# A change to a kernel

A Trainium2 kernel in raw Bass. Each change is traced through the code before it is run; then its result is given, and at the end why.

## The inputs

From the reference program:

~~~python
D_MODEL = 1024
BATCH = 1
SEQ = 128
DEPTH = 2
DEC_BATCH = 1
DEC_SEQ = 1024
PAST_LEN = 128
GRID_W = 64
N_EVEN = (DEPTH + 1) // 2
N_ODD = DEPTH // 2
EPS = 1e-6
W_A = D_MODEL
H_A = 8
BW_A = W_A // H_A
CONV_W = 4
LRU_C = 8.0
W_B = D_MODEL
G_B = 8
GW_B = W_B // G_B
IN_E = 2 * W_A + 2 * W_B
OUT_E = W_A + W_B
H_C = 8
DK_C = D_MODEL // H_C
DV_C = 2 * D_MODEL // H_C
QK_C = H_C * DK_C
W_C = H_C * DV_C
IN_O = 2 * QK_C + 3 * W_C + 4 * H_C
CHUNK = 128
kernel_name = 'hybrid_rglru_fourier_mlstm_step'
_drawn_inputs = setup_inputs
def setup_inputs(seed: int = 0) -> dict:
    key = jax.random.key(seed)
    ks = jax.random.split(key, 32)
    f32 = jnp.float32
    def nrm(k, shape, s):
        return jax.random.normal(k, shape, f32) * s
    u = jax.random.uniform(ks[0], (N_EVEN, 2, W_A), f32, 0.9, 0.999)
    a = u ** (1.0 / LRU_C)
    lru_lambda = jnp.log(a) - jnp.log1p(-a)
    b_if = jnp.concatenate([nrm(ks[1], (N_ODD, 2, 1, H_C), 0.1),
                            3.0 + 3.0 * jax.random.uniform(ks[2], (N_ODD, 2, 1, H_C), f32)], axis=2)
    return {
        'x_prompt': nrm(ks[3], (BATCH, SEQ, D_MODEL), 1.0),
        'x_sample': nrm(ks[4], (DEC_BATCH, DEC_SEQ, D_MODEL), 1.0),
        'c': nrm(ks[5], (DEC_BATCH, D_MODEL), 1.0),
        'state_lru': nrm(ks[6], (DEC_BATCH, N_EVEN, 2, W_A), 0.5),
        'state_mlstm_C': nrm(ks[7], (DEC_BATCH, N_ODD, 2, H_C, DK_C, DV_C), 0.05),
        'state_mlstm_n': nrm(ks[8], (DEC_BATCH, N_ODD, 2, H_C, DK_C), 0.5),
        'state_mlstm_m': jax.random.uniform(ks[9], (DEC_BATCH, N_ODD, 2, H_C), f32, 0.0, 2.0),
        'c_ctx': nrm(ks[10], (D_MODEL,), 1.0),
        'w_mod': nrm(ks[11], (DEPTH, D_MODEL, 3 * D_MODEL), 0.5 * D_MODEL ** -0.5),
        'b_mod': nrm(ks[12], (DEPTH, 3 * D_MODEL), 0.02),
        'g_pre': 1.0 + nrm(ks[13], (DEPTH, D_MODEL), 0.02),
        'g_post': 1.0 + nrm(ks[14], (DEPTH, D_MODEL), 0.02),
        'w_in_e': nrm(ks[15], (N_EVEN, D_MODEL, IN_E), D_MODEL ** -0.5),
        'conv_w': nrm(ks[16], (N_EVEN, CONV_W, W_A), CONV_W ** -0.5),
        'conv_b': nrm(ks[17], (N_EVEN, W_A), 0.02),
        'w_rg': nrm(ks[18], (N_EVEN, 2, H_A, BW_A, BW_A), BW_A ** -0.5),
        'b_rg': nrm(ks[19], (N_EVEN, 2, W_A), 0.02),
        'w_ig': nrm(ks[20], (N_EVEN, 2, H_A, BW_A, BW_A), BW_A ** -0.5),
        'b_ig': nrm(ks[21], (N_EVEN, 2, W_A), 0.02),
        'lru_lambda': lru_lambda,
        'w_four': nrm(ks[22], (N_EVEN, G_B, GW_B, GW_B), GW_B ** -0.5),
        'b_four': nrm(ks[23], (N_EVEN, W_B), 0.02),
        'w_out_e': nrm(ks[24], (N_EVEN, OUT_E, D_MODEL), OUT_E ** -0.5),
        'w_in_o': nrm(ks[25], (N_ODD, D_MODEL, IN_O), D_MODEL ** -0.5),
        'b_if': b_if,
        'w_out_o': nrm(ks[26], (N_ODD, W_C, D_MODEL), W_C ** -0.5),
    }
def setup_inputs(seed=0):
    import zlib
    import numpy as np
    out = dict(_drawn_inputs(seed))
    spreads = {}
    factors = {'state_mlstm_C': 8.0,
     'state_mlstm_n': 2.807,
     'state_mlstm_m': 4.761,
     'b_rg': 8.0,
     'b_ig': 6.779,
     'b_four': 6.792}
    for name, (base, spread) in spreads.items():
        noise = np.random.default_rng([zlib.crc32(name.encode()), seed]).standard_normal(out[name].shape)
        drawn = base * np.exp(spread * noise) if base else spread * noise
        out[name] = __import__('jax').numpy.asarray(drawn.astype(out[name].dtype))
    for name, factor in factors.items():
        out[name] = (out[name] * factor).astype(out[name].dtype)
    return out
~~~

## The kernel

This version passes the check below. Parts that the changes do not touch are left out, as marked.

~~~python
import numpy as np
import concourse.bass as bass
from concourse import mybir
F32, F32R = mybir.dt.float32, mybir.dt.float32r
ALU = mybir.AluOpType
ACT = mybir.ActivationFunctionType
ds = bass.ds
P = 128
D = 1024
KC = D // P
NCTX, NLAT = 128, 1024
T = NCTX + NLAT
NT = T // P
NJ, JW = 3, T // 3
H = 8
# ... lines 16 to 19 left out
LAT = NCTX + GAP
# ... lines 21 to 23 left out
    def __init__(self, eng, sem, base=0):
        self.eng, self.sem, self.base, self.n = eng, sem, base, 0
    def link(self, ins):
        ins.then_inc(self.sem, 1)
        self.n += 1
        self.eng.wait_ge(self.sem, self.base + self.n)
def build(nc, a, out):
    sem = nc.alloc_semaphore
    bottom = [(nc.sbuf_base + 31) // 32 * 32]
    def sb(name, shape, dt=F32, at=None):
        at = bottom if at is None else at
        t = nc.alloc_sbuf_tensor_at(name, list(shape), dt, offset=at[0])
        at[0] += (int(np.prod(shape[1:])) * 4 + 31) // 32 * 32
        assert at[0] <= nc.sbuf_usable_end, (name, at[0])
        return t
    h_at = bottom[0]
# ... lines 40 to 59 left out
    zone = bottom[0]
# ... lines 61 to 63 left out
    PS = nc.alloc_psum_tensor("psum_groups", [P, 2, 3, 512], F32)
    PX = nc.alloc_psum_tensor("psum_extra", [P, 2, 512], F32)
    y_dram = nc.dram_tensor("y_scratch", (16, P, T), F32).ap()
    x_dram = nc.dram_tensor("x_scratch", (T, D), F32).ap()
# ... lines 68 to 70 left out
    def w_load(sp, pair, slot, src):
        if not isinstance(pair, int) or pair >= 1:
            sp.wait_ge(w_lo, pair * 2 + slot - 1)
        sp.dma_start(WRAW[:, slot, :].rearrange("p (k n) -> p k n", k=src.shape[1]), src).then_inc(w_loaded[slot], 16)
# ... lines 75 to 82 left out
    def in_tile(w, col):
        return w.rearrange("(k p) n -> p k n", p=P)[:, :, ds(col, P)]
    def project(pe, pair, slot, group, hi, lo, k0=0, start=True, stop=True, ready=None, middle=None):
# ... lines 86 to 99 left out
    def project_group(pe, pair, slot, bank, g, hi, lo, k0=0, start=True, stop=True, ready=None, middle=None):
# ... lines 101 to 117 left out
    rows_in = [sem(f"x_rows_then_w_out_loaded_{k}") for k in range(KC)]
    normed, modulated, h_hi, h_lo = sem("x_normed"), sem("h_modulated"), sem("h_hi_ready"), sem("h_lo_ready")
    def modulate(eng, out, x, l, k, c):
        return eng.activation(out, x, ACT.Identity, scale=AM[:, l, k, c:c + 1], bias=SH[:, l, k, c:c + 1])
    mod_rest_ready, four_y_out, fourier_y_ready = sem("mod_rest_ready"), sem("fourier_y_stored"), sem("fourier_y_ready")
    mlstm_y_out, mlstm_evacuated, mlstm_turned_out = sem("y_stored"), sem("projection_evacuated"), sem("y_ready")
    mlstm_state_out = sem("context_state_stored")
    def setup_over(eng):
        eng.wait_ge(h_lo, KC)
    y_in = [[sem(f"{what}_loaded_{c}") for c in range(4)] for what in ("w_mod_then_y_tile_0", "y_tile_1")]
    Y_BASE = ((32, 16, 16, 16), (0, 0, 0, 0))
    yo_hi, yo_lo, y_used = sem("y_tile_hi_ready"), sem("y_tile_lo_ready"), sem("y_tile_used")
    wo_hi, wo_lo, first_lo = sem("w_out_hi_ready"), sem("w_out_lo_ready"), sem("first_operands_lo_ready")
# ... lines 131 to 135 left out
    diag_ready, x_turned = sem("x_rstd_diagonal_ready"), sem("x_turned_to_channels")
# ... lines 137 to 144 stand in the diff
    Y0LO = sb("y_tile_lo_0", [P, 2 * KC, P], F32R, at=stage_at)
    Y1HI = sb("y_tile_hi_1", [P, 2 * KC, P], F32R, at=stage_at)
    Y1RAW = sb("y_tile_raw_1", [P, 2 * KC, P], at=list(stage_at))
# ... lines 148 to 152 left out
    XR = sb("x_rows_residual", [P, 2, D], at=z)
    GAIN = sb("gain_rows_latent", [P, D], at=z)
    GAINC = [sb(f"gain_rows_context_{l}", [P, D], at=[(zone, h_at)[l] + 65536]) for l in range(2)]
# ... lines 156 to 203 stand in the diff
    def setup():
        XR = sb("x_rows", [P, NT, D], at=[h_at])
# ... lines 206 to 218 left out
        x_in = rows_in + [sem("x_loaded_8")]
# ... lines 220 to 229 left out
        def on_sync(sp):
# ... lines 231 to 332 left out
        def on_vector(dve):
# ... lines 334 to 362 left out
            for k in range(KC):
# ... lines 364 to 371 left out
                dve.tensor_tensor(HLO[:, k, :], TMP[:, k % 2, :], HHI[:, k, :].bitcast(F32), ALU.subtract).then_inc(h_lo, 1)
        return {"sync": on_sync, "gpsimd": on_gpsimd, "tensor": on_tensor, "scalar": on_scalar, "vector": on_vector}
# ... lines 374 to 386 stand in the diff
    mix_zone = [zone + scan_bytes]
# ... lines 388 to 409 left out
    S = sb("butterfly", [P, 2, 4, 2, P], at=mix_zone)
    M = sb("butterfly_mid", [P, 4, 2, P], at=mix_zone)
# ... lines 412 to 417 left out
    def lru():
# ... lines 419 to 426 left out
        A = sb("decay", [P, 2, TP], at=z)
# ... lines 428 to 434 left out
        y_ready, y_out = lru_y_ready, lru_y_out
        lam_steps, prm_ready = sem("lambda_abs_then_exp"), sem("lru_params_ready")
        scanned, summed, summed_ctx = sem("states_ready"), sem("states_added"), sem("context_y_ready")
# ... lines 438 to 685 left out
    def fourier():
# ... lines 687 to 692 left out
        y_out = four_y_out
        ua_out, ub_out, zb_out = (sem(s) for s in ("ua_ready", "ub_ready", "zb_ready"))
        y_ready = fourier_y_ready
# ... lines 696 to 698 left out
        def on_sync(sp):
            def w_mod_columns(q):
                if q:
                    sp.wait_ge(mod_part, q)
                src = a["w_mod"][0][:, 2 * D:3 * D] if q == 0 else a["w_mod"][1][:, (q - 1) * D:q * D]
# ... lines 704 to 718 left out
            for c in range(2):
                for n in range(2):
                    y_load(sp, 0, n, c)
            sp.wait_ge(y_out, 16 * 4)
            for n in range(2):
# ... lines 724 to 735 stand in the diff
                pool.dma_start(y_dram[ds(i + KC, 1)].rearrange("a p t -> p (a t)"), YT[:]).then_inc(y_out, 16)
            with pool.Fori(0, KC // 2 - 1) as m:
                for slot in range(2):
                    pool.wait_ge(cw_done, m * 2 + 1 + slot)
# ... lines 740 to 750 stand in the diff
            pe.wait_ge(table_in, 48)
# ... lines 752 to 849 left out
        def on_vector(dve):
# ... lines 851 to 887 left out
            def outputs(i, first):
                dve.wait_ge(f_done, i + 1)
                if first:
                    dve.wait_ge(lru_y_out, KC * 16)
                else:
                    dve.wait_ge(y_out, i * 16)
                b4 = B4[:, ds(i, 1)]
                by_k1 = "p (k2 k1) -> p k1 k2"
                dve.scalar_tensor_tensor(YT[:, 0:NCTX], PS[:, 1, 2, 0:P], b4, GZ[:, 0:NCTX], ALU.add, ALU.mult)
                ch.link(dve.scalar_tensor_tensor(
                    YT[:, NCTX:T].rearrange(by_k1, k1=8), PS[:, 1, 0:2, :].rearrange("p b (k n) -> p (b k) n", n=P), b4,
                    GZ[:, NCTX:T].rearrange(by_k1, k1=8), ALU.add, ALU.mult))
                dve.sem_inc(y_ready, 1)
# ... lines 901 to 913 left out
            for q in range(4):
                bias = BM[:, 0, 16:24] if q == 0 else BM[:, 1, 8 * q - 8:8 * q]
                src = PX[:, q // 2, q % 2 * 256:q % 2 * 256 + 256].rearrange("p (b j r) -> p j b r", b=2, j=4)[:, :, :, 0:2]
# ... lines 917 to 922 left out
            for l, at in ((0, 0), (1, 24)):
                ins = dve.tensor_tensor(GP[:, l], MD[:, at:at + 8, :], GN[:, 1, l, :].unsqueeze(2).to_broadcast([P, 8, 2]),
# ... lines 925 to 930 stand in the diff
        SEQ = 4 * KC
        def bank(n):
            return PS[:, 0, n % 3, :]
# ... lines 934 to 939 left out
        def out_half(t):
# ... lines 941 to 946 stand in the diff
                    sp.wait_ge(x_out, 16 * (NT * l + t - 1))
                    if l == 0:
                        sp.wait_ge(x_turned, t - 1)
                if l:
                    src = x_dram[t * P:(t + 1) * P, :]
                else:
                    src = a["x_prompt"][0] if t == 0 else a["x_sample"][0, (t - 1) * P:t * P, :]
                sp.dma_start(XR[:, t % 2, :], src).then_inc(mod_then_residual_in[t % 2], 16)
            def store_x(t):
                sp.wait_ge(x_pool, NT * l + t + 1)
                sp.wait_ge(x_ready, NT * l + t + 1)
                if l:
                    dst = out["y_prompt"][0] if t == 0 else out["y_sample"][0, (t - 1) * P:t * P, :]
                else:
                    dst = x_dram[t * P:(t + 1) * P, :]
# ... lines 962 to 968 stand in the diff
                    elif n + 2 == NS - 1:
                        sp.wait_ge(x_pool, NT * l + 2 * c + 1)
                        y_load(sp, l, n + 2, c)
# ... lines 972 to 984 left out
            if next_tiles:
                w_load(sp, *at_seq(SEQ + 2), next_tiles[2])
                w_load(sp, *at_seq(SEQ + 3), next_tiles[3])
# ... lines 988 to 1014 stand in the diff
                for c, dst in ((1, PX[:]), (0, PS[:, 1, 0:2, :])):
                    for k in range(KC):
                        ins = pe.matmul(dst[:, k // 4, k % 4 * P:(k % 4 + 1) * P],
                                        GP[:, l, k, c:c + 1].to_broadcast([P, P]), IDENT[:],
                                        start=True, stop=True, skip_group_check=True)
                    ins.then_inc(gain_rows, 1)
            def turn(t):
                pe.wait_ge(diag_ready, t + 1)
                for k in range(KC):
# ... lines 1024 to 1040 stand in the diff
                elif n >= NT + 3:
                    pe.wait_ge(scaled, 2 * (NT * l + t - 2))
# ... lines 1043 to 1053 stand in the diff
                def q_part(g):
                    return project_group(pe, *at_seq(SEQ + 1), PS[:, 0, g, 0:JW], g, h2hi, h2lo)
# ... lines 1056 to 1067 left out
        def on_scalar(act):
# ... lines 1069 to 1074 left out
            def second_half(t):
                used(act, l, NT + t, 3)
                act.wait_ge(*((x_ready, NT * l + t) if t else (half_out, NT * (l + 1))))
                act.activation(OUTB[:], bank(NT + t), ACT.Square, accum_out=SSB[:, t:t + 1]).then_inc(square_sum, 1)
# ... lines 1079 to 1081 left out
                act.activation(YSTD[:, t:t + 1], SSB[:, t:t + 1], ACT.Sqrt, scale=1.0 / D, bias=SSA[:, t:t + 1]).then_inc(y_std, 1)
            def square_x(t):
# ... lines 1084 to 1089 left out
                act.wait_ge(x_sum, t + 1)
                act.activation(XSTD[:, t:t + 1], SSX[:, t:t + 1], ACT.Sqrt, scale=1.0 / D, bias=EPSB[:]).then_inc(x_std, 1)
# ... lines 1092 to 1106 stand in the diff
            wo_split_hi(act, l, 1, 0)
            for c in range(4):
                y_split_hi(act, l, 3, c)
            for n in range(3, NS + 1):
                t = n - NT
                if t <= 0:
                    first_half(n - 1)
                    if n == 3:
# ... lines 1115 to 1118 left out
                        act.activation(GAIN[:].rearrange("p (b n) -> p b n", b=2), PS[:, 1, 0:2, :], ACT.Copy).then_inc(gain_ready, 1)
# ... lines 1120 to 1139 left out
        def on_vector(dve):
# ... lines 1141 to 1169 left out
                                      op).then_inc(h_arg, 1)
# ... lines 1171 to 1185 stand in the diff
            for n in range(3, NS + 1):
                t = n - NT
                if t <= 0:
                    for c in ((n - 2,) if n < 7 else (5, 6) if n == 7 else (7,) if n == 8 else ()):
                        wo_split_lo(dve, l, 1, c)
                    if t == 0:
                        dve.wait_ge(half_out, NT * (l + 1))
                        dve.tensor_scalar(SSA[:], SSA[:], 1.0 / D, EPS, ALU.mult, ALU.add).then_inc(mean_ready, 1)
# ... lines 1194 to 1208 left out
                if l == 0 and t >= 1:
# ... lines 1210 to 1216 stand in the diff
    QCOL, KCOL, VCOL, OCOL, ZCOL = 0, D, 2 * D, 4 * D, 6 * D
    SEQ0 = 33
    ROWS_N = 40
    rows_dram = nc.dram_tensor("gate_rows", (2, 2, H, T), F32).ap()
# ... lines 1221 to 1226 stand in the diff
        V0 = sb("v_rows_0", [P, NT, DV1], at=z)
# ... lines 1228 to 1231 left out
        GP_ROWS = sb("gate_products", [P, T], at=list(z))
# ... lines 1233 to 1243 left out
        BI, BF, M0 = (sb("row_" + n, [ROWS_N, 1], at=z) for n in ("b_i", "b_f", "m0"))
        MP, ME, DR, NM = (sb("chunk_" + n, [ROWS_N, NT], at=z) for n in ("m_before", "m_end", "decay", "m_new"))
# ... lines 1246 to 1255 left out
        IG, FG, E, S, S2, RST, M = (sb("rows_" + n, [ROWS_N, T], at=rows_z) for n in (
            "i", "f", "e", "s", "s2", "reset", "m"))
        WI, WK, B, DEL, A = IG, FG, E, S, RST
        parts = ((0, 0), (1, 32))
        small_in, rows_sb = sem("gate_small_loaded"), sem("gates_in_sbuf")
        cleared, moved, f_ready, exp_ready, args_ready, exps_ready, neg_ready = (sem(s) for s in (
            "rows_cleared", "rows_moved", "f_rows_ready", "exp_f_ready", "exponents_ready", "exponentials_ready",
            "max_rows_ready"))
# ... lines 1264 to 1268 left out
        KS_BANK = [BANK[2], BANK[3], BANK[4], BANK[0], BANK[1], BANK[2]]
        ROUNDS = [(0, 4), (4, 8), (8, 9)]
        mask_in, ones_ready = sem("causal_loaded"), sem("v_ones_ready")
        rows_in, carry_in, c_in = sem("max_rows_loaded"), sem("carry_rows_loaded"), sem("state_loaded")
        va_done, evacuated = sem("v_first_product"), mlstm_evacuated
        ks_done, ks_out = sem("k_and_scores_done"), sem("k_and_scores_evacuated")
        turned, post_out = sem("h_turned"), mlstm_turned_out
        y_out = mlstm_y_out
# ... lines 1277 to 1280 left out
        g_ready = sem("gate_ready")
        chain = sem("mlstm_dve_chain")
        def pair(j, n):
            if isinstance(j, int):
                return at_seq(SEQ0 + n if j == 0 else SEQ0 + 8 * j - 4 + n - (4 if j == H else 0))
            return j * 4 + (SEQ0 - 4 + n) // 2, (SEQ0 - 4 + n) % 2
        def jobs(j):
            return range(4) if isinstance(j, int) and j == 0 else range(4, 8) if isinstance(j, int) and j == H else range(8)
# ... lines 1289 to 1292 left out
        def tile_source(j, n):
            last = jobs(j)[-1]
            if n > last:
                return tile_source(j + 1, n - last - 1 + (4 if isinstance(j, int) and j == H - 1 else 0))
            if n in (2, 3):
                return v_tile(j, n - 2)
            if n < 2:
                return in_tile(w_o, j * P + (QCOL, KCOL)[n])
            return in_tile(w_o, j * DV + ((OCOL, ZCOL)[n % 2] + (n - 4) // 2 * P - DV))
        def run(eng, body, chained=None):
# ... lines 1303 to 1316 left out
        def on_sync(sp):
# ... lines 1318 to 1335 stand in the diff
                    for d in range(2):
# ... lines 1337 to 1340 left out
            def store_y(h):
                sp.wait_ge(post_out, h * 5 + 5)
                sp.dma_start(y_dram[ds(h * 2, 2)].rearrange("b p t -> p b t"),
                             G[:].rearrange("p (b t) -> p b t", b=2)).then_inc(y_out, 16)
            def load_weights_of(j, p, after=None, count=0):
                if after:
                    sp.wait_ge(after, count)
                sp.dma_start(DM[p][:], rows_dram[0, :, ds(j, 1)].rearrange("d h t -> (d h) t").partition_broadcast(P)
                             ).then_inc(rows_in, 16)
            def body(j, p, qkv, ml, post):
# ... lines 1351 to 1359 left out
                if ml:
                    sp.dma_start(QW[:], rows_dram[1, :, ds(h, 1)].rearrange("d h t -> (d h) t").partition_broadcast(P)
                                 ).then_inc(carry_in, 16)
                    with nc.allow_non_contiguous_dma("normalisers, one element per partition"):
                        for d in range(2):
                            sp.dma_start(C[:, d, 0:DV], a["state_mlstm_C"][0, 0, d, ds(h, 1)].rearrange("h k v -> k (h v)")
                                         ).then_inc(c_in, 16)
                            sp.dma_start(C[:, d, DV:DV1], a["state_mlstm_n"][0, 0, d, ds(h, 1)].rearrange("h k -> k h")
# ... lines 1368 to 1374 stand in the diff
                        store_y(h - 1)
                    if ml and n == max(first, 5):
# ... lines 1377 to 1394 stand in the diff
            for d, r in parts:
                pool.dma_start(rows_dram[0, d], M[r:r + H, :]).then_inc(m_stored, 16)
            with nc.allow_non_contiguous_dma("one element per partition"):
                for d, r in parts:
                    pool.dma_start(out["new_m"][0, 0, d].rearrange("(h o) -> h o", o=1), NM[r:r + H, 0:1]).then_inc(m_out, 16)
            pool.wait_ge(exps_ready, 4)
            for d, r in parts:
                pool.dma_start(rows_dram[1, d], WI[r:r + H, :]).then_inc(stored, 16)
                pool.dma_start(dec_dram[d], DR[r:r + H, :]).then_inc(stored, 16)
# ... lines 1404 to 1408 left out
        def on_tensor(pe):
# ... lines 1410 to 1472 left out
            def values(j, first, last, done, middle=None):
                for k in range(KC):
# ... lines 1475 to 1481 left out
                    for t in range(first, last):
                        n = t - first
                        dst = PS[:, 0, n // 2, n % 2 * DV:(n % 2 + 1) * DV]
# ... lines 1485 to 1492 left out
            def body(j, p, qkv, ml, post):
                h, q = j - 1, 1 - p
                def job(n, middle=None):
                    if n not in jobs(j) or isinstance(j, int) and j == 0 and n == 0:
                        return
                    if not isinstance(j, int) or j or n:
                        pe.wait_ge(evacuated, before(j, n))
                    if n == 2:
                        values(j, 0, 6, va_done, middle)
                    elif n == 3:
                        values(j, 6, 9, None)
                    else:
                        project(pe, *pair(j, n), 0, h2hi, h2lo, middle=middle)
                def steps(*some):
                    if ml:
                        for s in some:
                            step(h, q, s, post)
                def turn_before():
                    if post:
# ... lines 1512 to 1521 stand in the diff
                    job(2, turn_before)
                    steps(0)
                    job(3)
# ... lines 1525 to 1533 left out
                else:
                    job(4, turn_before)
                    steps(0)
                    job(5, lambda: steps(1))
                    steps(2)
# ... lines 1539 to 1545 stand in the diff
            group = PS[:, 0, :, 0:JW]
            rows = PS[:, 0].rearrange("p b (t n) -> p (b t) n", n=DV)
            def weights(j, p):
                act.wait_ge(d_args, j + 1)
                act.activation(DM[p][:], DM[p][:], ACT.Exp).then_inc(d_exp, 1)
            def body(j, p, qkv, ml, post):
# ... lines 1552 to 1563 stand in the diff
                    else:
                        projected(act, *pair(j, n))
# ... lines 1566 to 1573 left out
                    elif n in (4, 6):
                        if post or n == 6:
                            act.wait_ge(g_ready, j * 2 + ((n - 4) // 2 - 2))
                        ins = act.activation(by_bank(TO[:]), group, ACT.Tanh, scale=0.5)
                    else:
                        b = (n - 5) // 2
                        if b == 0 and post:
                            act.wait_ge(y_out, j * 16 - 16)
# ... lines 1582 to 1586 left out
                    if n == 0 and not ml:
                        act.wait_ge(f_ready, 1)
                        act.activation(E[:], FG[:], ACT.Abs).then_inc(f_abs, 1)
# ... lines 1590 to 1598 stand in the diff
            run(act, body)
        def on_vector(dve):
# ... lines 1601 to 1603 left out
            def forget_gates(between):
                dve.wait_ge(moved, 64)
                dve.wait_ge(small_in, 16 * 7)
                dve.tensor_scalar(FG[:], FG[:], BF[:, 0:1], None, ALU.add).then_inc(f_ready, 1)
                ch.link(dve.tensor_scalar(IG[:], IG[:], BI[:, 0:1], None, ALU.add))
                dve.wait_ge(f_ready, 1)
                dve.wait_ge(exp_ready, 1)
                log1p(dve, ch, E[:], S[:], S2[:], between)
                ch.link(dve.scalar_tensor_tensor(S[:], FG[:], 0.0, S[:], ALU.min, ALU.subtract))
                dve.tensor_tensor_scan(B[0:H, :], RST[0:H, :], S[0:H, :], 0.0, op0=ALU.mult, op1=ALU.add)
# ... lines 1614 to 1619 stand in the diff
                for t0, t1 in ((0, NCTX), (NCTX, T)):
                    for d, r in parts:
                        w = slice(t0, t1) if d == 0 else slice(t1 - 1, None if t0 == 0 else t0 - 1, -1)
                        first = 0.0 if t0 == 0 else M0[r:r + H, 0:1]
                        ins = dve.tensor_tensor_scan(M[r:r + H, w], DEL[r:r + H, w], A[r:r + H, w], first,
                                                     op0=ALU.add, op1=ALU.max)
                ch.link(ins)
                ch.link(dve.tensor_tensor(S2[:], B[:], M[:], ALU.add))
                dve.tensor_copy(MP[0:H, 1:2], M0[0:H, :])
                dve.tensor_copy(MP[32:40, 8:9], M0[32:40, :])
                dve.tensor_copy(MP[0:H, 2:9], S2[0:H, 255:T - 1:P])
                dve.tensor_copy(MP[32:40, 1:8], S2[32:40, 256::P])
                dve.tensor_copy(ME[0:H, :], M[0:H, P - 1::P])
                dve.tensor_copy(ME[32:40, :], M[32:40, 0::P])
                dve.tensor_copy(NM[0:H, 0:1], S2[0:H, P - 1:P])
                ch.link(dve.tensor_copy(NM[32:40, 0:1], S2[32:40, 0:1]))
                rows3 = "r (c n) -> r c n"
                spread = [ROWS_N, NT, P]
                dve.tensor_tensor(WI[:].rearrange(rows3, n=P), MP[:].unsqueeze(2).to_broadcast(spread),
                                  M[:].rearrange(rows3, n=P), ALU.subtract)
                dve.tensor_tensor(WK[:].rearrange(rows3, n=P), A[:].rearrange(rows3, n=P),
                                  ME[:].unsqueeze(2).to_broadcast(spread), ALU.subtract)
                ch.link(dve.tensor_tensor(DR[:], MP[:], ME[:], ALU.subtract))
                dve.sem_inc(args_ready, 1)
                ch.link(dve.tensor_scalar(M[:], M[:], -1.0, None, ALU.mult))
                dve.sem_inc(neg_ready, 1)
# ... lines 1646 to 1725 left out
            def gate(j, b):
# ... lines 1727 to 1729 left out
                dve.scalar_tensor_tensor(g, TO[:], 1.0, g, ALU.add, ALU.mult).then_inc(g_ready, 1)
            def body(j, p, qkv, ml, post):
                h, q = j - 1, 1 - p
                def split(n):
                    w_split_lo(dve, *pair(j, n))
                def steps(*some):
# ... lines 1736 to 1746 stand in the diff
                    weigh_k(h)
                    split(2)
# ... lines 1749 to 1766 left out
                else:
                    split(5)
                    weigh_k(h)
                    weigh_scores(h, q)
# ... lines 1771 to 1783 stand in the diff
                    self.before = ch.n
# ... lines 1785 to 1789 left out
                    ch.base, ch.n = 0, self.before + 2 * LINKS * (H // 2 - 2)
# ... lines 1791 to 1807 stand in the diff
            for phase in phases:
                phase["sync"](sp)
        @block.gpsimd
        def _(pool):
# ... lines 1812 to 1814 left out
        def _(pe):
# ... lines 1816 to 1818 left out
        def _(act):
# ... lines 1820 to 1822 left out
        def _(dve):
            for phase in phases:
                phase["vector"](dve)
def consts():
    b, k1, k2 = np.arange(P)[:, None, None], np.arange(8)[None, :, None], np.arange(P)[None, None, :]
# ... lines 1828 to 1854 left out
~~~

## The check

Each version is built for the chip and then run in the instruction-level simulator with its race detector on. The run must end, and the outputs must be finite and agree with the reference within bounds. A version can fail by a data race, a semaphore race, a deadlock, NaN or inf, wrong values, a read of memory that it has not written, or a refusal by the build. The simulator fills memory that was never written with NaN and refuses most reads of bytes that still belong to an earlier tile. The race detector takes semaphore waits and drains, with what follows from them, as order. Queue order serves between TensorE's matmuls and transposes, except in the row-tile case below; on another engine it does not order a compute instruction's write after an earlier compute instruction's read, whatever the distance. It also counts as data races, when nothing orders them, two engines on one PSUM bank and 32-partition quadrant, reads included; two matmuls from different row tiles of one tiling mode into one bank and quadrant; and two Pool instructions in which different Q7 cores both read or both write the same 16 partitions, the cores being counted from each operand's start partition. A wait on an engine's compute instruction covers its earlier compute instructions. Most reads of SBUF or PSUM bytes last written under another tensor's name are refused, padding included.

## Change 1, to the kernel above

~~~diff
--- before.py
+++ after.py
@@ -137,8 +137,18 @@
     h_arg, h2_hi, h2_lo = sem("h_in_psum"), sem("h2_hi_ready"), sem("h2_lo_ready")
     DH = D // 2
     NS = 2 * NT
-    WO = [sb(f"w_out_half_{b}", [P, KC, 2, 2 * DH], F32R, at=[(zone, h_at)[b]]) for b in range(2)]
-    WORAW = [sb(f"w_out_raw_{b}", [P, KC, 2, 2 * DH], at=[(zone, h_at)[b]]) for b in range(2)]
+    EARLY = 2
+    def wo_place(l, b, c):
+        if l and c < EARLY:
+            b = 1 - b
+        return (zone, h_at)[b] + c * 8 * D
+    WO = [[[sb(f"w_out_{l}_{b}_{c}", [P, 2, 2 * DH], F32R, at=[wo_place(l, b, c)]) for c in range(KC)]
+           for b in range(2)] for l in range(2)]
+    WORAW = [[[sb(f"w_out_raw_{l}_{b}_{c}", [P, 2 * DH], at=[wo_place(l, b, c) + 4 * D]) for c in range(KC)]
+              for b in range(2)] for l in range(2)]
+    first_at = [h_at + EARLY * 8 * D]
+    YF = sb("y_first", [P, 2, 2, 4, P], F32R, at=list(first_at))
+    YFRAW = sb("y_first_raw", [P, 2, 2, 4, P], at=first_at)
     Y0HI = [sb(f"y_tile_hi_0_{l}", [P, 2 * KC, P], F32R, at=[(h_at, zone)[l] + 65536]) for l in range(2)]
     stage_at = [h_at + 73728]
     Y0RAW = sb("y_tile_raw_0", [P, 2 * KC, P], at=list(stage_at))
@@ -156,48 +166,57 @@
     OUTB = sb("out_second_half", [P, DH], at=z)
     DIAG = sb("x_rstd_diagonal", [P, P], at=z)
     SSA, SSB, SSX, YSTD, XSTD = (sb("rows_" + n, [P, NT], at=z) for n in ("ssa", "ssb", "ssx", "ystd", "xstd"))
+    FIRST = [(0, 0), (1, 0), (0, 1), (1, 1), (2, 0), (2, 1), (0, 2), (1, 2), (2, 2), (0, 3), (1, 3), (2, 3)]
     def y_order(n, c):
-        return 2 * c + n if n < 2 else 4 * n + c
+        return FIRST.index((n, c)) if n < 3 else 4 * n + c
     def used(eng, l, n, c):
         eng.wait_ge(y_used, 4 * NS * l + y_order(n, c) + 1)
     def y_hi_at(l, n, c):
+        if l and n < 2 and c == 0:
+            return YF[:, n, 0]
         if n == NS - 1:
             return Y2[:, c, 0]
         return (Y1HI if n % 2 else Y0HI[l])[:, 4 * c:4 * c + 4, :]
     def y_lo_at(l, n, c):
+        if l and n < 2 and c == 0:
+            return YF[:, n, 1]
         if n == NS - 1:
             return Y2[:, c, 1]
         return (Y1LO if n % 2 else Y0LO)[:, 4 * c:4 * c + 4, :]
-    def y_raw_at(n, c):
+    def y_raw_at(l, n, c):
+        if l and n < 2 and c == 0:
+            return YFRAW[:, n, 1]
         if n == NS - 1:
             return Y2RAW[:, c, 1]
         return (Y1RAW if n % 2 else Y0RAW)[:, 4 * c:4 * c + 4, :]
     def y_load(sp, l, n, c):
         src = y_dram[4 * c:4 * c + 4].rearrange("k p t -> p k t")[:, :, n % NT * P:(n % NT + 1) * P]
-        sp.dma_start(y_raw_at(n, c), src).then_inc(y_in[n % 2][c], 16)
+        sp.dma_start(y_raw_at(l, n, c), src).then_inc(y_in[n % 2][c], 16)
     def y_split_hi(act, l, n, c):
         act.wait_ge(y_in[n % 2][c], Y_BASE[n % 2][c] + 16 * (NT * l + n // 2 + 1))
-        act.activation(y_hi_at(l, n, c), y_raw_at(n, c), ACT.Copy).then_inc(yo_hi, 1)
+        act.activation(y_hi_at(l, n, c), y_raw_at(l, n, c), ACT.Copy).then_inc(yo_hi, 1)
     def y_split_lo(eng, l, n, c):
         eng.wait_ge(yo_hi, 4 * NS * l + y_order(n, c) + 1)
-        first = n < 2 and c == 0
-        eng.tensor_tensor(y_lo_at(l, n, c), y_raw_at(n, c), y_hi_at(l, n, c).bitcast(F32), ALU.subtract
-                          ).then_inc(first_lo if first else yo_lo, 1)
+        eng.tensor_tensor(y_lo_at(l, n, c), y_raw_at(l, n, c), y_hi_at(l, n, c).bitcast(F32), ALU.subtract
+                          ).then_inc(yo_lo, 1)
     def y_split(eng, l, n, c):
-        eng.wait_ge(yo_lo, (4 * NS - 2) * l + y_order(n, c) - 1)
+        eng.wait_ge(yo_lo, 4 * NS * l + y_order(n, c) + 1)
     def wo_load(sp, l, b, c):
         src = (a["w_out_e"], a["w_out_o"])[l][0].rearrange("(k p) n -> p k n", p=P)[:, 2 * c:2 * c + 2, b * DH:(b + 1) * DH]
-        sp.dma_start(WORAW[b][:, c, 1].rearrange("p (k n) -> p k n", k=2), src).then_inc(rows_in[c], 16)
+        sp.dma_start(WORAW[l][b][c][:].rearrange("p (k n) -> p k n", k=2), src).then_inc(rows_in[c], 16)
     def wo_split_hi(act, l, b, c):
         act.wait_ge(rows_in[c], 16 * (2 * l + b + 2))
-        act.activation(WO[b][:, c, 0], WORAW[b][:, c, 1], ACT.Copy).then_inc(wo_hi, 1)
+        act.activation(WO[l][b][c][:, 0], WORAW[l][b][c][:], ACT.Copy).then_inc(wo_hi, 1)
     def wo_split_lo(eng, l, b, c):
         eng.wait_ge(wo_hi, KC * (2 * l + b) + c + 1)
-        first = b == 0 and c < 4
-        eng.tensor_tensor(WO[b][:, c, 1], WORAW[b][:, c, 1], WO[b][:, c, 0].bitcast(F32), ALU.subtract
+        first = l == 0 and b == 0 and c < 4
+        eng.tensor_tensor(WO[l][b][c][:, 1], WORAW[l][b][c][:], WO[l][b][c][:, 0].bitcast(F32), ALU.subtract
                           ).then_inc(first_lo if first else wo_lo, 1)
     def wo_split(eng, l, b, c):
-        eng.wait_ge(wo_lo, (2 * KC - 4) * l + KC * b + c - 3)
+        if l == 0 and b == 0 and c < 4:
+            eng.wait_ge(first_lo, c + 1)
+        else:
+            eng.wait_ge(wo_lo, 2 * KC * l + KC * b + c - 3)
     def outputs_over(eng):
         eng.wait_ge(x_out, 16 * NT)
         eng.wait_ge(h2_lo, NT)
@@ -374,13 +393,15 @@
     def log1p(dve, ch, E, S, S2, between=None):
         ch.link(dve.tensor_scalar(S, E, 2.0, None, ALU.add))
         ch.link(dve.reciprocal(S, S))
+        if between:
+            between("inverted")
         ch.link(dve.tensor_tensor(S, S, E, ALU.mult))
         ch.link(dve.tensor_tensor(S2, S, S, ALU.mult))
         ch.link(dve.tensor_scalar(E, S2, 1.0 / 17, None, ALU.mult))
         for m in range(7, 0, -1):
             ch.link(dve.scalar_tensor_tensor(E, E, 1.0 / (2 * m + 1), S2, ALU.add, ALU.mult))
-            if between:
-                between(m)
+        if between:
+            between("summed")
         ch.link(dve.scalar_tensor_tensor(E, E, 1.0, S, ALU.add, ALU.mult))
         ch.link(dve.tensor_scalar(S, E, 2.0, None, ALU.mult))
     scan_bytes = 4 * ((4 * 2 * TP + 31) // 32 * 32)
@@ -724,12 +745,17 @@
                 y_load(sp, 0, n, 2)
             sp.wait_ge(y_ready, KC)
             wo_load(sp, 0, 0, 4)
+            for c in range(2):
+                used(sp, 0, 0, c)
+                y_load(sp, 0, 2, c)
             sp.wait_ge(y_out, 16 * KC)
             wo_load(sp, 0, 0, 5)
             for n in range(2):
                 y_load(sp, 0, n, 3)
             for c in range(6, KC):
                 wo_load(sp, 0, 0, c)
+            used(sp, 0, 0, 2)
+            y_load(sp, 0, 2, 2)
         def on_gpsimd(pool):
             def store_y(i):
                 pool.wait_ge(y_ready, i + 1)
@@ -740,11 +766,9 @@
                     pool.dma_start(WF[:, slot, :], a["w_four"][0][ds(m * 2 + 2 + slot, 1)].rearrange("a p n -> p (a n)")
                                    ).then_inc(wf_in[slot], 16)
                     store_y(m * 2 + slot)
-            store_y(KC - 2)
             for c in range(4):
                 wo_split_lo(pool, 0, 0, c)
-            for n in range(2):
-                y_split_lo(pool, 0, n, 0)
+            store_y(KC - 2)
             store_y(KC - 1)
             pool.wait_ge(y_out, 16 * KC)
         def on_tensor(pe):
@@ -925,6 +949,8 @@
                                         ALU.mult)
             ch.link(ins)
             dve.sem_inc(mod_rest_ready, 1)
+            for n in range(2):
+                y_split_lo(dve, 0, n, 0)
             outputs(KC - 1, False)
         return {"sync": on_sync, "gpsimd": on_gpsimd, "tensor": on_tensor, "scalar": on_scalar, "vector": on_vector}
     def outputs(l, next_tiles):
@@ -941,6 +967,27 @@
             return OUTA[:, t + 1, :]
         def gain(t):
             return GAINC[l] if t == 0 else GAIN
+        def products(pe, n, k):
+            b, c = n // NT, k // 4
+            if k % 4 == 0:
+                y_split(pe, l, n, c)
+            y_hi, y_lo = y_hi_at(l, n, c)[:, k % 4, :], y_lo_at(l, n, c)[:, k % 4, :]
+            w = [WO[l][b][k // 2][:, part, k % 2 * DH:(k % 2 + 1) * DH] for part in range(2)]
+            for m, (y, part) in enumerate(((y_hi, 0), (y_lo, 0), (y_hi, 1))):
+                ins = pe.matmul(bank(n), y, w[part], start=k == 0 and m == 0, stop=k == 2 * KC - 1 and m == 2)
+            if k % 4 == 3:
+                ins.then_inc(y_used, 1)
+        def first_products(pe, k0, k1):
+            if l and k0 == 0:
+                pe.wait_ge(mlstm_evacuated, 8 * H)
+            for k in range(k0, k1):
+                if k % 2 == 0:
+                    wo_split(pe, l, 0, k // 2)
+                for n in range(2):
+                    products(pe, n, k)
+        def alone(pe, k0, k1):
+            for k in range(k0, k1):
+                products(pe, 2, k)
         def on_sync(sp):
             def load_residual(t):
                 if t >= 2:
@@ -962,7 +1009,7 @@
                 sp.dma_start(dst, XR[:, t % 2, :]).then_inc(x_out, 16)
             for n in range(NS):
                 t = n - NT
-                for c in range(4):
+                for c in range(3 if n == 0 else 0, 4):
                     if n + 2 < NS - 1:
                         used(sp, l, n, c)
                         y_load(sp, l, n + 2, c)
@@ -988,27 +1035,11 @@
             else:
                 sp.wait_ge(x_out, 16 * NT * (l + 1))
         def on_gpsimd(pool):
-            if l:
-                wo_split_lo(pool, l, 0, 0)
-                for n in range(2):
-                    y_split_lo(pool, l, n, 0)
-                for c in range(1, 4):
-                    wo_split_lo(pool, l, 0, c)
             for t in range(NT):
                 pool.wait_ge(mod_then_residual_in[t % 2], 16 * (2 + (NT + 1 - t % 2) // 2 * l + t // 2))
                 pool.wait_ge(scaled, 2 * (NT * l + t) + 1)
                 pool.tensor_tensor(XR[:, t % 2, 0:DH], out_half(t), XR[:, t % 2, 0:DH], ALU.add).then_inc(x_pool, 1)
         def on_tensor(pe):
-            def products(n, k):
-                b, c = n // NT, k // 4
-                if k % 4 == 0 and (n >= 2 or c):
-                    y_split(pe, l, n, c)
-                y_hi, y_lo = y_hi_at(l, n, c)[:, k % 4, :], y_lo_at(l, n, c)[:, k % 4, :]
-                w = [WO[b][:, k // 2, part, k % 2 * DH:(k % 2 + 1) * DH] for part in range(2)]
-                for m, (y, part) in enumerate(((y_hi, 0), (y_lo, 0), (y_hi, 1))):
-                    ins = pe.matmul(bank(n), y, w[part], start=k == 0 and m == 0, stop=k == 2 * KC - 1 and m == 2)
-                if k % 4 == 3:
-                    ins.then_inc(y_used, 1)
             def spread_gain():
                 pe.wait_ge(mod_rest_ready, 1)
                 pe.wait_ge(*((mlstm_turned_out, 5 * H) if l else (fourier_y_ready, KC)))
@@ -1024,17 +1055,13 @@
                     ins = pe.matmul(h_view(t)[:, k, :], XR[:, t % 2, k * P:(k + 1) * P], DIAG[:],
                                     start=True, stop=True, skip_group_check=True)
                 ins.then_inc(x_turned, 1)
-            if l:
-                pe.wait_ge(mlstm_evacuated, 8 * H)
-            pe.wait_ge(first_lo, 10 if l else 6)
-            for k in range(2 * KC):
-                if k == 4 and l:
-                    pe.wait_ge(first_lo, 12)
-                if k >= KC and k % 2 == 0:
-                    wo_split(pe, l, 0, k // 2)
-                for n in range(2):
-                    products(n, k)
-            for n in range(2, NS):
+            first_products(pe, *((6, 8) if l else (0, 8)))
+            alone(pe, 0, 8)
+            for c in (2, 3):
+                first_products(pe, 4 * c, 4 * c + 4)
+                alone(pe, 4 * c, 4 * c + 4)
+            spread_gain()
+            for n in range(3, NS):
                 t = n - NT
                 if 3 <= n < NT + 3:
                     pe.wait_ge(half_out, NT * l + n - 2)
@@ -1043,11 +1070,9 @@
                 for k in range(2 * KC):
                     if n == NT and k % 2 == 0:
                         wo_split(pe, l, 1, k // 2)
-                    products(n, k)
+                    products(pe, n, k)
                     if k == 11 and l == 0 and t >= 1:
                         turn(t - 1)
-                if n == 2:
-                    spread_gain()
             if next_tiles:
                 def gates_part(g):
                     return project_group(pe, *at_seq(SEQ), PS[:, 1, g, 0:JW], g, h2hi, h2lo)
@@ -1092,15 +1117,14 @@
             def next_h(t):
                 act.wait_ge(h_arg, 2 * t + 2)
                 act.activation(h_cols(H2HI, t), h_view(t), ACT.Copy).then_inc(h2_hi, 1)
-            for c in range(4):
-                if l or c >= 2:
+            for n, c in FIRST[:-1]:
+                if l and c == 0 and n < 2:
+                    continue
+                if n == 0 and (l or c >= 2):
                     wo_split_hi(act, l, 0, 2 * c)
-                for n in range(2):
-                    y_split_hi(act, l, n, c)
-                if l or c >= 2:
+                y_split_hi(act, l, n, c)
+                if n == 1 and (l or c >= 2):
                     wo_split_hi(act, l, 0, 2 * c + 1)
-            for c in range(3):
-                y_split_hi(act, l, 2, c)
             first_half(0)
             y_split_hi(act, l, 2, 3)
             first_half(1)
@@ -1171,15 +1195,12 @@
             def rest_of_h(t):
                 dve.wait_ge(h2_hi, t + 1)
                 dve.tensor_tensor(h_cols(H2LO, t), h_view(t), h_cols(H2HI, t).bitcast(F32), ALU.subtract).then_inc(h2_lo, 1)
-            for c in range(1, 4):
-                if c >= 2:
+            for n, c in FIRST[6 if l else 2:]:
+                if n == 0 and c >= 2:
                     wo_split_lo(dve, l, 0, 2 * c)
-                for n in range(2):
-                    y_split_lo(dve, l, n, c)
-                if c >= 2:
+                y_split_lo(dve, l, n, c)
+                if n == 1 and c >= 2:
                     wo_split_lo(dve, l, 0, 2 * c + 1)
-            for c in range(4):
-                y_split_lo(dve, l, 2, c)
             wo_split_lo(dve, l, 1, 0)
             for c in range(4):
                 y_split_lo(dve, l, 3, c)
@@ -1210,7 +1231,8 @@
                     modulate_h(t - 1)
             if l == 0:
                 rest_of_h(NT - 1)
-        return {"sync": on_sync, "gpsimd": on_gpsimd, "tensor": on_tensor, "scalar": on_scalar, "vector": on_vector}
+        return {"sync": on_sync, "gpsimd": on_gpsimd, "tensor": on_tensor, "scalar": on_scalar, "vector": on_vector,
+                "first_products": first_products}
     w_o = a["w_in_o"][0]
     DK, DV = P, 2 * P
     DV1 = DV + 1
@@ -1221,6 +1243,7 @@
     dec_dram = nc.dram_tensor("decay_rows", (2, H, NT), F32).ap()
     def v_tile(j, half):
         return w_o.rearrange("(k p) n -> p k n", p=P)[:, 4 * half:4 * half + 4, ds(j * DV + VCOL, DV)]
+    last_outputs = outputs(1, None)
     def mlstm():
         z = [h_at]
         by_parity = [(sb(f"q_t_{p}", [P, T], at=z), sb(f"k_t_{p}", [P, T], at=z)) for p in range(1)]
@@ -1318,18 +1341,20 @@
             outputs_over(sp)
             sp.dma_start(MK[:], a["causal"]).then_inc(mask_in, 16)
             sp.dma_start(RST[:], a["reset"]).then_inc(small_in, 16)
+            w_load(sp, *pair(0, 3), tile_source(0, 3))
             sp.wait_ge(cleared, 1)
+            sp.wait_ge(rows_sb, 1)
+            for d, r in parts:
+                for n, dst in enumerate((IG, FG)):
+                    first = P - 4 * H + (2 * d + n) * H
+                    sp.dma_start(dst[r:r + H, :], GP_ROWS[first:first + H, :]).then_inc(moved, 16)
+            sp.wait_ge(cleared, 2)
             with nc.allow_non_contiguous_dma("vectors, one element per partition"):
                 for d, r in parts:
                     sp.dma_start(BI[r:r + H, :], a["b_if"][0, d, 0].rearrange("(h o) -> h o", o=1)).then_inc(small_in, 16)
                     sp.dma_start(BF[r:r + H, :], a["b_if"][0, d, 1].rearrange("(h o) -> h o", o=1)).then_inc(small_in, 16)
                     sp.dma_start(M0[r:r + H, :], a["state_mlstm_m"][0, 0, d].rearrange("(h o) -> h o", o=1)
                                  ).then_inc(small_in, 16)
-            sp.wait_ge(rows_sb, 1)
-            for d, r in parts:
-                for n, dst in enumerate((IG, FG)):
-                    first = P - 4 * H + (2 * d + n) * H
-                    sp.dma_start(dst[r:r + H, :], GP_ROWS[first:first + H, :]).then_inc(moved, 16)
             def context_state(h):
                 sp.wait_ge(c_ready, h * 8 + 1)
                 with nc.allow_non_contiguous_dma("normalisers, one element per partition"):
@@ -1368,7 +1393,12 @@
                                          ).then_inc(c_in, 16)
                 if qkv and ml:
                     load_weights_of(j, p)
-                first = jobs(j)[0] + (4 if ml and not post else 2 if ml else 3)
+                if not qkv:
+                    for c in range(EARLY):
+                        wo_load(sp, 1, 0, c)
+                    for n in range(2):
+                        y_load(sp, 1, n, 0)
+                first = jobs(j)[0] + (4 if ml and not post else 2 if ml else 4)
                 for n in range(first, jobs(j)[-1] + (3 if qkv else 1)):
                     w_load(sp, *pair(j, n), tile_source(j, n))
                     if post and n == max(first, 4):
@@ -1377,18 +1407,25 @@
                         context_state(h)
             run(sp, body)
             projected(sp, *pair(H, 7))
-            wo_load(sp, 1, 0, 0)
-            for c in range(3):
-                sp.wait_ge(y_out, 16 * (2 * c + 2))
-                for n in range(2):
-                    y_load(sp, 1, n, c)
-                wo_load(sp, 1, 0, 2 * c + 1)
-                wo_load(sp, 1, 0, 2 * c + 2)
-            wo_load(sp, 1, 0, KC - 1)
+            sp.wait_ge(y_out, 16 * 6)
+            wo_load(sp, 1, 0, 2)
+            for n in range(2):
+                y_load(sp, 1, n, 1)
+            wo_load(sp, 1, 0, 3)
+            wo_load(sp, 1, 0, 4)
+            for n in range(2):
+                y_load(sp, 1, n, 2)
+            for c in range(5, KC):
+                wo_load(sp, 1, 0, c)
+            for c in range(2):
+                used(sp, 1, 0, c)
+                y_load(sp, 1, 2, c)
             store_y(H - 1)
             sp.wait_ge(y_out, 16 * H)
             for n in range(2):
                 y_load(sp, 1, n, 3)
+            used(sp, 1, 0, 2)
+            y_load(sp, 1, 2, 2)
             sp.wait_ge(cc_out, 64 * H)
         def on_gpsimd(pool):
             pool.wait_ge(neg_ready, 1)
@@ -1512,10 +1549,12 @@
                         turn_h(h - 1, True)
                 job(0)
                 if ml and not post:
+                    job(1)
                     gates_to_tokens()
                 if ml:
                     k_and_scores(h, q, post, range(0, 3))
-                job(1)
+                if not ml or post:
+                    job(1)
                 if ml:
                     k_and_scores(h, q, post, range(3, 6))
                 if qkv:
@@ -1539,7 +1578,12 @@
                     job(6, lambda: steps(3))
                     steps(4)
                     job(7, lambda: steps(5))
-                    steps(6, 7, 8)
+                    steps(6)
+                    last_outputs["first_products"](pe, 0, 2)
+                    steps(7)
+                    last_outputs["first_products"](pe, 2, 4)
+                    steps(8)
+                    last_outputs["first_products"](pe, 4, 6)
             run(pe, body)
             turn_h(H - 1, False)
         def on_scalar(act):
@@ -1552,12 +1596,6 @@
                 h = j - 1
                 if ml:
                     w_split_hi(act, *pair(j, jobs(j)[0] + 1))
-                if ml and not post:
-                    act.wait_ge(args_ready, 1)
-                    act.activation(WI[:], WI[:], ACT.Exp).then_inc(exps_ready, 1)
-                    act.activation(E[:], S2[:], ACT.Exp, scale=-1.0).then_inc(exps_ready, 1)
-                    act.activation(WK[:], WK[:], ACT.Exp).then_inc(exps_ready, 1)
-                    act.activation(DR[:], DR[:], ACT.Exp).then_inc(exps_ready, 1)
                 for n in jobs(j):
                     if n == 2:
                         act.wait_ge(va_done, j + 1)
@@ -1590,9 +1628,20 @@
                         act.wait_ge(f_abs, 1)
                         act.activation(E[:], E[:], ACT.Exp, scale=-1.0).then_inc(exp_ready, 1)
                     if n == 0 and ml and not post:
+                        act.wait_ge(args_ready, 1)
+                        act.activation(WI[:], WI[:], ACT.Exp).then_inc(exps_ready, 1)
+                        act.activation(E[:], S2[:], ACT.Exp, scale=-1.0).then_inc(exps_ready, 1)
+                        act.activation(WK[:], WK[:], ACT.Exp).then_inc(exps_ready, 1)
+                        act.activation(DR[:], DR[:], ACT.Exp).then_inc(exps_ready, 1)
+                    if n == 1 and ml and not post:
                         weights(h, 1 - p)
                     if qkv and ml and n == 6:
                         weights(j, p)
+                    if not qkv and n == 4:
+                        for c in range(EARLY):
+                            wo_split_hi(act, 1, 0, c)
+                        for t in range(2):
+                            y_split_hi(act, 1, t, 0)
             w_split_hi(act, *pair(0, 1))
             outputs_over(act)
             act.activation(by_bank(GP_ROWS[96:128, :]), PS[96:128, 1, :, 0:JW], ACT.Copy).then_inc(rows_sb, 1)
@@ -1614,6 +1663,7 @@
                 ch.link(dve.tensor_tensor_scan(B[32:40, ::-1], RST[32:40, ::-1], S[32:40, ::-1], 0.0, op0=ALU.mult,
                                                op1=ALU.add))
                 ch.link(dve.memset(DEL[:], 0.0))
+                between("added")
                 ch.link(dve.tensor_tensor(A[:], IG[:], B[:], ALU.subtract))
                 dve.tensor_copy(DEL[0:H, 256::P], B[0:H, 255:T - 1:P])
                 ch.link(dve.tensor_copy(DEL[32:40, 255:T - 1:P], B[32:40, 256::P]))
@@ -1736,11 +1786,12 @@
                     for s in some:
                         step(h, s, post)
                 if not ml:
-                    forget_gates(lambda m: split(2) if m == 6 else split(3) if m == 2 else None)
-                    split(4)
+                    split(2)
+                    forget_gates(lambda at: split({"inverted": 3, "summed": 4, "added": 5}[at]))
                 elif qkv:
-                    split(1)
-                    if not post:
+                    if post:
+                        split(1)
+                    else:
                         token_scalars()
                         exponents(h, q)
                         dve.memset(V[1][:, :, DV:DV1].rearrange("p t o -> p (t o)"), 1.0).then_inc(ones_ready, 1)
@@ -1771,13 +1822,22 @@
                     finish_y(h - 1)
                     steps(0)
                     split(6)
+                    wo_split_lo(dve, 1, 0, 0)
                     steps(1, 2)
                     split(7)
+                    wo_split_lo(dve, 1, 0, 1)
                     gate(j, 0)
                     steps(3, 4)
+                    for t in range(2):
+                        y_split_lo(dve, 1, t, 0)
                     steps(5, 6)
+                    wo_split_lo(dve, 1, 0, 2)
+                    steps(7)
+                    for t in range(2):
+                        y_split_lo(dve, 1, t, 1)
+                    steps(8)
+                    wo_split_lo(dve, 1, 0, 3)
                     gate(j, 1)
-                    steps(7, 8)
             LINKS = 60
             class Heads:
                 def start(self):
@@ -1791,17 +1851,20 @@
             w_split_lo(dve, *pair(0, 1))
             outputs_over(dve)
             dve.memset(V[0][:, :, DV:DV1].rearrange("p t o -> p (t o)"), 1.0)
-            for t in (IG, FG, BI, BF, M0, M, MP, ME, NM):
-                ins = dve.memset(t[:], 0.0)
-            ch.link(ins)
-            dve.sem_inc(cleared, 1)
+            for some in ((IG, FG), (BI, BF, M0, M, MP, ME, NM)):
+                for t in some:
+                    ins = dve.memset(t[:], 0.0)
+                ch.link(ins)
+                dve.sem_inc(cleared, 1)
             dve.wait_ge(mask_in, 16)
             run(dve, body, Heads())
+            for c in range(2):
+                y_split_lo(dve, 1, 2, c)
             finish_y(H - 1)
         return {"sync": on_sync, "gpsimd": on_gpsimd, "tensor": on_tensor, "scalar": on_scalar, "vector": on_vector}
     gate_col = a["w_in_o"].shape[2] - P
     phases = [setup(), lru(), fourier(),
-              outputs(0, [in_tile(w_o, gate_col), in_tile(w_o, 0), in_tile(w_o, D), v_tile(0, 0)]), mlstm(), outputs(1, None)]
+              outputs(0, [in_tile(w_o, gate_col), in_tile(w_o, 0), in_tile(w_o, D), v_tile(0, 0)]), mlstm(), last_outputs]
     with nc.Block() as block:
         @block.sync
         def _(sp):
~~~

### Trace

1. Hunks in order.
- WO/WORAW split per (l, b, c); for l=1, c<2 halves swap between `zone` and `h_at`; new YF/YFRAW at h_at+16384.
- `FIRST`/`y_order` renumber `y_used`, `yo_hi`, `yo_lo`; `y_split_lo` always increments `yo_lo`; `first_lo` now serves only w_out l=0, b=0, c<4.
- `log1p` callbacks become "inverted"/"summed"; a third, "added", follows the DEL memset.
- Fourier: SP loads y (2,0..2); Pool splits w_out before `store_y(KC - 2)`; DVE takes y lo (0,0),(1,0).
- Outputs: `products`, `first_products`, `alone`; n=2 interleaves with n=0,1; `spread_gain` moves; SP skips n=0, c<3; `outputs(1, None)` is built earlier.
- Mlstm start: `w_load` of pair(0,3) moves up, `cleared` becomes two counts, the row moves precede the vectors.
- Mlstm end: early w_out/y loads and splits; products between steps.
- Body 1: PE job(1) precedes the gate turn; the exponentials move into Act's n=0 and `weights` into n=1.

2. Bytes. WO is [P,2,1024] fp32 = 8192 bytes = 8*D. WORAW sits at +4*D = 4096, exactly WO[:,1]. The subtract is in place and PE reads it back as WO, so the name at the last write matches. YF is 2*2*4*128*4 = 8192 bytes at h_at+16384..24576; raw is YFRAW[:, n, 1] and lo is YF[:, n, 1], the same bytes. Layer 1's WO(0,0..1) fill h_at..+16384, next to YF. WO(1,1,2) lands on YF; its load site is left out.

3. Y counts. PE increments `y_used` at k%4==3. l=0: first_products(0,8) gives (0,0),(1,0),(0,1),(1,1); alone(0,8) gives (2,0),(2,1); then (0,2),(1,2),(2,2),(0,3),(1,3),(2,3). That is `FIRST`, and n=3 continues at 12 = 4*3. Act issues FIRST[:-1] with (2,3) after `first_half(0)`. DVE in layer 0 does two in fourier, then FIRST[2:]. In layer 1, Act does two in body 8, then FIRST[2:-1]; DVE does (0,0),(1,0),(0,1),(1,1), then (2,0),(2,1), then FIRST[6:]. `y_split` waits 72*l+order+1; each layer supplies 72. Closed.

4. w_out counts. In layer 0 `wo_lo` receives c=4..7 (1..4) and eight for b=1 (5..12); the waits c-3 and 8+c-3 agree. Layer 1 waits 16+c-3 = 13 for c=0, the thirteenth increment; b=1, c=0 waits 21 after 12+8. DVE's order is 0,1,2,3 in body 8, then 4..7. `first_lo` gets four from Pool, waited at c+1. `rows_in[c]` inside `wo_load` is the outer list; the local `rows_in` of mlstm does not reach that closure.

5. Fourier: can DVE block before `outputs(KC - 1)`? It waits `yo_hi` 1 and 2 from Act's next phase. SP's loads of c=0,1 precede its `y_out` 64 wait, so they do not need head KC-1's output. Act's fourier tail is left out; no printed wait there needs the last `y_ready`. Pool's `wo_split_lo` now precedes store_y(6), and DVE's output 7 needs y_out 112, so Act's w_out splits must not need store 6. SP's printed waits before those halves are mod_part and y_out 64 at most. No cycle in print.

6. Fourier SP: `used(sp, 0, 0, 0)` waits 1 and `(0,1)` waits 3. Both need only first_products(0,8), with w_out c<4 and loaded tiles. `used(sp,0,0,2)` waits 7: (0,2), needing w_out 4 and 5, loaded before, and (2,0),(2,1), loaded before. w_out 6,7 are issued ahead of it. Act and DVE reach (2,2) after splitting w_out 5, so that load can complete. Outputs' SP then takes only c=3 of n=0. The y_in[0][c] count for n=2 is base+32, one load each. Closed.

7. Bank 2 starts earlier through `alone`. Its k=0 waits on `yo_lo` for (2,0), a DVE instruction after DVE's whole fourier phase, itself after Act's hi split, which follows Act's fourier. So earlier readers of PS[:,0,2] are ordered. `spread_gain` still waits for the last y result before writing PS[:,1,0:2].

8. Mlstm start. Pair(0,3) is sequence 36, slot 0; `w_load` waits `w_lo` 35, met by DVE's split of 34 before `outputs_over(dve)`. IG and FG are cleared at count 1 through a link; BI, BF, M0 at count 2. `small_in` totals 1+6 = 7 and `moved` totals 4*16 = 64. The added link precedes `run`, and `self.before = ch.n` takes it in. M's later readers follow count 2 on DVE's chain.

9. Weight splits. Body 0: split(2)=35, 36, 37, and "added" 38. Pair(1,1) = 33+8-4+1 = 38, so body 1's `split(1)` is rightly gone. Its hi is Act's first act in body 1, ahead of the `args_ready` wait. This matters: DVE waits for that hi before producing args_ready. With the exponentials at n=0's end no cycle closes. SP's loads of 37 and 38 need lo 35 and 36, both earlier.

10. Body 1. PE: job(0), job(1), gates, scores. job(1) needs Act's evacuation of n=0, issued before the exponentials, and lo 38 from body 0. Act n=1 evacuates, then `weights` waits d_args, which follow PE's gate turn; the turn does not need `weights`. No cycle. Could k's evacuation for head 1 overwrite rows that the gate turn reads, since job(1) now precedes it? The row placement lines are left out; nothing printed shows an overlap.

11. Body 8 early loads. p=0, so head 7 uses parity 1 and the parity-0 buffers (q and k 9216 bytes, V0 9252, more left out) are past use once head 6's steps end. SP's `wo_load(sp, 1, 0, c)` follows the QW and C loads, which also have to wait for head 6's readers; those waits are in omitted lines. `y_load(1,n,0)` reads heads 0 and 1 with no adjacent `y_out` wait. Act already waited y_out 32 in body 3 before writing the gate half; SP's later weight loads wait on DVE lo splits that follow Act's hi splits. Order therefore reaches SP through those semaphores, not through DMA queue order, which the Trainium skill's DMA page says is no order.

12. Body 8 progress. DVE's w_out 0,1 need Act n=4, which needs g_ready 14, already there. Act n=6 needs g_ready 15, and gate(8,0) precedes steps 3,4. DVE's w_out 2 after step 6 needs Act past n=7, so PE job(7) with step 5, and SP's load after it. DVE has done step 5. The y (t,1) loads need y_out 96: heads 0..5. PE products(0,2) wait evacuated 64, so PS[:,0] banks 0,1 are free; steps use the other group. Each open sum has its own bank, so one `start` does not clear the other's bits, as the PSUM page requires.

13. Tail: DVE waits hi (2,1) before `finish_y(H - 1)`. That needs SP's `used(1,0,1)` at 72+3, hence PE first_products(6,8) after `turn_h(H-1)`. Would turn_h wait for finish_y inside head 7? `post_out` counts five parts, and BANK has at least indices 0..4, so five parts fit five banks; the lines themselves are left out. w_out 3's lo follows step 8, before this. SP then reaches `store_y(H-1)`. With the turn self-contained it drains.

14. `outputs(1, None)` earlier only creates closures; w_o, YF and the semaphores exist already. PE skips k<6 in layer 1, having done it in body 8.

15. Weighing: all counters and callbacks agree. The riskiest new access is the early w_out/y load over parity-0 memory, closed by parity and by the SP waits that the adjacent QW/C loads need. Next are the tail wait and the moved gate turn. No printed line fails, so the forecast is a pass, with doubt left by omitted waits.

Verdict before the run: it passes the check (chance of passing: 73 in 100).

### Result

The version failed with a data race.

~~~text
RaceCondition: Single-core race (core 0)
READ(out_gate_199) without proper synchronization with prior op WRITE(out_gate_199) which is DVE instruction #1507, but this READ is only synchronized with DVE instructions through #1506.
Prior Instruction I-15234 : DVE TensorScalarPtr wait:S[mlstm_dve_chain]>=508 out=[dt.float32@out_gate_199_set+1152:[[2304, 128], [1, 1152]]] in=[dt.float32@o_tanh_200_set:[[1152, 128], [1, 1152]], 1, dt.float32@out_gate_199_set+1152:[[2304, 128], [1, 1152]]] op0=AluOpType.add reverse0=False op1=AluOpType.mult reverse1=False apply_transpose=False is_tensor_scalar_addr=False is_scalar_tensor_tensor=True is_tensor_tensor_scan=False negate_second_output=False  update:S[gate_ready]++1
Current Instruction I-15244 : DVE TensorTensor wait:S[h_turned]>=38 out=[dt.float32@out_gate_199_set+1024:[[2304, 128], [1, 512]]] in=[dt.float32@out_gate_199_set+1024:[[2304, 128], [1, 512]], dt.float32@psum_groups_set+2560:[[3072, 128], [1, 512]]] op=AluOpType.mult  update:S[y_ready]++1
~~~

## Trying a fix

The prior write is DVE's gate(8, 1): it writes out_gate_199 elements 1152 to 2303 and increments gate_ready. The reader, in finish_y(H - 1), waits h_turned 38 and multiplies elements 1024 to 1535, so 1152 to 1535 overlap. Before the change, steps(7, 8) followed `gate(j, 1)`, and likely their chain links covered it. Now `gate(j, 1)` closes body 8, and only y_split_lo(1, 2, c), which waits yo_hi, precedes the reader. DVE queue order is no order here. The repair needs a DVE wait on that gate. Act waits g_ready 15 at j = 8, n = 6 for gate(8, 0), so gate(8, 1) brings 16, which is 2 * H. Waiting at the tail keeps the moved splits; gate(8, 0) still has steps after it.

~~~diff
--- before.py
+++ after.py
@@ -1861,4 +1861,5 @@
             for c in range(2):
                 y_split_lo(dve, 1, 2, c)
+            dve.wait_ge(g_ready, 2 * H)
             finish_y(H - 1)
         return {"sync": on_sync, "gpsimd": on_gpsimd, "tensor": on_tensor, "scalar": on_scalar, "vector": on_vector}
~~~

The wait names the increment of the very write in the message and stands before every piece of finish_y(H - 1). The gate is issued earlier on DVE, so the wait adds no cycle, provided the count is 16, which Act's wait of 15 supports. The run had already reached the third piece, so the tail's early part drains. What remains is a later race over the early layer 1 loads and placements, which this stop may have hidden. Chance of passing: 80 in 100.

The patched version passed the check.

The pass bears out the missing wait and the count 16, and the race that the forecast feared behind it did not show. The patched version was not run on a chip. The patch cures the fault with one wait that covers only that gate and the DVE instructions before it, and it gives up no part of the change. The chain links in steps 7 and 8, and the "third piece" of `finish_y`, are guesses at left-out lines. The try says that only `y_split_lo(1, 2, c)` precedes the reader. If the reader is the third piece, the first two pieces of `finish_y(H - 1)` stand before it as well. Another mend may be to put `gate(j, 1)` back before the last steps, which would take back that reordering; it was not run.

## Why change 1 failed

The check's rule decides the case: queue order on DVE does not order a read after a write, and a wait on an engine's compute instruction covers, of that engine's compute instructions, only that one and its earlier ones. `gate` ends in `.then_inc(g_ready, 1)`, outside the chain. No printed line waits for the sixteenth count, so `gate(8, 1)` was safe only through a later DVE instruction that was waited for. Likely that was a link in steps 7 and 8.

On the chip the Trainium skill's VectorE page says the DRAIN does not make a same-engine read after write safe: the tail of a tile just written was read stale without a semaphore. It also says one intervening DVE op removes that, and the `y_split_lo` calls for `(2, 0)` and `(2, 1)` stand between. Harm is therefore unclear.

The trace in hindsight. No step visited the move of `gate(j, 1)`. Step 1 lists "products between steps" for body 8 and omits it; step 12 uses `gate(8,0)` only to test for deadlock; step 13 examines the tail for progress, never for what `finish_y(H - 1)` reads. The trace never asked what order between DVE instructions the reshuffle left.

Step 7 holds: it names PE's wait on `yo_lo` for (2,0), and by the check's rule that wait covers the earlier DVE instructions and, through `yo_hi`, the earlier Act ones. Step 13's conclusion that the tail drains is borne out by the patched version. Step 15's "No printed line fails" was wrong, because the moved `gate(j, 1)` and its lone `g_ready` increment are printed, though the read in `finish_y` is in left-out lines. It named the early load over parity-0 memory as the riskiest access; the message does not bear on it, and the patched version passed with that load in place.

To carry over. When an instruction on DVE, Act or Pool is moved past the instructions that used to follow it, find the next conflicting access to its bytes, on the same engine too, and name the wait that covers the moved instruction. That may be a wait on its own semaphore or on a later compute instruction of its engine.
